# Start-up loads of the activations in column halves, and the placement of depthwise-conv taps in the last pw1 window

A Trainium2 kernel in raw Bass, reviewed for correctness before it was run.

## The reference

~~~python
import math
import jax, jax.numpy as jnp
from jax import lax
import numpy as np
D_MODEL = 2048
BATCH = 1
SEQ = 256
DEPTH = 2
DEC_BATCH = 8
DEC_SEQ = 8
PAST_LEN = 2048
PAGE_SIZE = 128
N_MIXERS = 2
N_CONV_LAYERS = (DEPTH + 1) // 2
N_MLSTM_LAYERS = DEPTH // 2
CONV_WIDTH = 31
CONV_STATE = CONV_WIDTH - 1
N_HEADS = 8
DV_HEAD = D_MODEL // N_HEADS
DQK_HEAD = DV_HEAD // 2
CHUNK = 64
D_FF = -(-8 * D_MODEL // (3 * 256)) * 256
RMS_EPS = 1e-6
LN_EPS = 1e-5
kernel_name = 'hybrid_conformer_conv_mlstm_decoder_step'
def _dense(x, w):
    return jnp.einsum('btd,de->bte', x, w)
def rms_norm(x, g):
    xf = x.astype(jnp.float32)
    y = xf * lax.rsqrt(jnp.mean(xf * xf, axis=-1, keepdims=True) + RMS_EPS)
    return (y * g.astype(jnp.float32)).astype(x.dtype)
def layer_norm(x, g, b):
    xf = x.astype(jnp.float32)
    xc = xf - jnp.mean(xf, axis=-1, keepdims=True)
    var = jnp.mean(xc * xc, axis=-1, keepdims=True)
    y = xc * lax.rsqrt(var + LN_EPS) * g.astype(jnp.float32) + b.astype(jnp.float32)
    return y.astype(x.dtype)
def conv_mixer(x, past_u, w_pw1, b_pw1, w_dw, b_dw, ln_g, ln_b, w_pw2, b_pw2):
    a, g = jnp.split(_dense(x, w_pw1) + b_pw1, 2, axis=-1)
    u = a * jax.nn.sigmoid(g)
    u_full = jnp.concatenate([past_u.astype(u.dtype), u], axis=1)
    y = lax.conv_general_dilated(
        u_full, w_dw[:, None, :], window_strides=(1,), padding='VALID',
        dimension_numbers=('NWC', 'WIO', 'NWC'), feature_group_count=D_MODEL) + b_dw
    y = jax.nn.silu(layer_norm(y, ln_g, ln_b))
    out = _dense(y, w_pw2) + b_pw2
    return out, u_full[:, -CONV_STATE:]
def mlstm_cell(q, k, v, log_i, log_f, C0, n0, m0):
    B, T = q.shape[0], q.shape[1]
    L = math.gcd(T, CHUNK)
    nc = T // L
    def to_chunks(a):
        a = a.reshape((B, nc, L) + a.shape[2:])
        return jnp.swapaxes(jnp.moveaxis(a, 1, 0), 2, 3)
    causal = jnp.tril(jnp.ones((L, L), dtype=bool))
    def step(carry, inp):
        C, n, m = carry
        qb, kb, vb, ib, fb = inp
        b = jnp.cumsum(fb, axis=-1)
        a_inter = b + m[..., None]
        d_intra = b[..., :, None] - b[..., None, :] + ib[..., None, :]
        d_intra = jnp.where(causal, d_intra, -jnp.inf)
        m_t = jnp.maximum(a_inter, jnp.max(d_intra, axis=-1))
        w_inter = jnp.exp(a_inter - m_t)
        s = jnp.einsum('bhtk,bhsk->bhts', qb, kb) * jnp.exp(d_intra - m_t[..., None])
        num = (w_inter[..., None] * jnp.einsum('bhtk,bhkv->bhtv', qb, C)
               + jnp.einsum('bhts,bhsv->bhtv', s, vb))
        den = w_inter * jnp.einsum('bhtk,bhk->bht', qb, n) + jnp.sum(s, axis=-1)
        h = num / jnp.maximum(jnp.abs(den), jnp.exp(-m_t))[..., None]
        m_new = m_t[..., -1]
        g_state = jnp.exp(b[..., -1] + m - m_new)
        g_rows = jnp.exp(b[..., -1:] - b + ib - m_new[..., None])
        kw = kb * g_rows[..., None]
        C_new = g_state[..., None, None] * C + jnp.einsum('bhsk,bhsv->bhkv', kw, vb)
        n_new = g_state[..., None] * n + jnp.sum(kw, axis=2)
        return (C_new, n_new, m_new), h
    (C, n, m), hs = lax.scan(step, (C0, n0, m0), tuple(map(to_chunks, (q, k, v, log_i, log_f))))
    h = jnp.moveaxis(jnp.swapaxes(hs, 2, 3), 0, 1).reshape(B, T, N_HEADS, DV_HEAD)
    return h, C, n, m
def mlstm_mixer(x, C0, n0, m0, w_q, w_k, w_v, w_o, w_i, b_i, w_f, b_f, g_mh, w_out):
    B, T, _ = x.shape
    f32 = jnp.float32
    q = _dense(x, w_q).reshape(B, T, N_HEADS, DQK_HEAD).astype(f32) * (DQK_HEAD ** -0.5)
    k = _dense(x, w_k).reshape(B, T, N_HEADS, DQK_HEAD).astype(f32)
    v = _dense(x, w_v).reshape(B, T, N_HEADS, DV_HEAD).astype(f32)
    log_i = (_dense(x, w_i) + b_i).astype(f32)
    log_f = jax.nn.log_sigmoid((_dense(x, w_f) + b_f).astype(f32))
    o = jax.nn.sigmoid(_dense(x, w_o))
    h, C, n, m = mlstm_cell(q, k, v, log_i, log_f,
                            C0.astype(f32), n0.astype(f32), m0.astype(f32))
    h = h * lax.rsqrt(jnp.mean(h * h, axis=-1, keepdims=True) + RMS_EPS)
    h = h.reshape(B, T, D_MODEL) * g_mh.astype(f32)
    out = _dense(o * h.astype(x.dtype), w_out)
    return out, C.astype(C0.dtype), n.astype(n0.dtype), m.astype(m0.dtype)
def swiglu_ffn(x, w_gate, w_up, w_down):
    return _dense(jax.nn.silu(_dense(x, w_gate)) * _dense(x, w_up), w_down)
def setup_inputs(seed: int = 0) -> dict:
    key = jax.random.key(seed)
    ks = iter(jax.random.split(key, 40))
    def nrm(shape, scale):
        return scale * jax.random.normal(next(ks), shape, jnp.float32)
    D = D_MODEL
    NC, NM = N_CONV_LAYERS, N_MLSTM_LAYERS
    HK = N_HEADS * DQK_HEAD
    HV = N_HEADS * DV_HEAD
    return {
        'x_prompt': nrm((BATCH, SEQ, D), 1.0),
        'x_sample': nrm((DEC_BATCH, DEC_SEQ, D), 1.0),
        'cache_conv': nrm((NC, DEC_BATCH, CONV_STATE, D), 0.5),
        'state_C': nrm((NM, DEC_BATCH, N_HEADS, DQK_HEAD, DV_HEAD), 0.3),
        'state_n': nrm((NM, DEC_BATCH, N_HEADS, DQK_HEAD), 0.3),
        'state_m': nrm((NM, DEC_BATCH, N_HEADS), 0.5),
        'conv_w_pw1': nrm((NC, D, 2 * D), D ** -0.5),
        'conv_b_pw1': nrm((NC, 2 * D), 0.02),
        'conv_w_dw': nrm((NC, CONV_WIDTH, D), CONV_WIDTH ** -0.5),
        'conv_b_dw': nrm((NC, D), 0.02),
        'conv_ln_g': 1.0 + nrm((NC, D), 0.05),
        'conv_ln_b': nrm((NC, D), 0.02),
        'conv_w_pw2': nrm((NC, D, D), D ** -0.5),
        'conv_b_pw2': nrm((NC, D), 0.02),
        'mlstm_w_q': nrm((NM, D, HK), D ** -0.5),
        'mlstm_w_k': nrm((NM, D, HK), D ** -0.5),
        'mlstm_w_v': nrm((NM, D, HV), D ** -0.5),
        'mlstm_w_o': nrm((NM, D, HV), D ** -0.5),
        'mlstm_w_i': nrm((NM, D, N_HEADS), D ** -0.5),
        'mlstm_b_i': -3.0 + nrm((NM, N_HEADS), 0.1),
        'mlstm_w_f': nrm((NM, D, N_HEADS), D ** -0.5),
        'mlstm_b_f': 3.0 + nrm((NM, N_HEADS), 0.1),
        'mlstm_g_norm': 1.0 + nrm((NM, HV), 0.05),
        'mlstm_w_out': nrm((NM, HV, D), HV ** -0.5),
        'ffn_w_gate': nrm((DEPTH, D, D_FF), D ** -0.5),
        'ffn_w_up': nrm((DEPTH, D, D_FF), D ** -0.5),
        'ffn_w_down': nrm((DEPTH, D_FF, D), D_FF ** -0.5),
        'norm_mix_pre': 1.0 + nrm((DEPTH, D), 0.05),
        'norm_mix_post': 1.0 + nrm((DEPTH, D), 0.05),
        'norm_ffn_pre': 1.0 + nrm((DEPTH, D), 0.05),
        'norm_ffn_post': 1.0 + nrm((DEPTH, D), 0.05),
    }
def reference(x_prompt, x_sample, cache_conv, state_C, state_n, state_m,
              conv_w_pw1, conv_b_pw1, conv_w_dw, conv_b_dw, conv_ln_g, conv_ln_b,
              conv_w_pw2, conv_b_pw2,
              mlstm_w_q, mlstm_w_k, mlstm_w_v, mlstm_w_o, mlstm_w_i, mlstm_b_i,
              mlstm_w_f, mlstm_b_f, mlstm_g_norm, mlstm_w_out,
              ffn_w_gate, ffn_w_up, ffn_w_down,
              norm_mix_pre, norm_mix_post, norm_ffn_pre, norm_ffn_post):
    conv_zero = jnp.zeros((BATCH, CONV_STATE, D_MODEL), cache_conv.dtype)
    C_zero = jnp.zeros((BATCH, N_HEADS, DQK_HEAD, DV_HEAD), state_C.dtype)
    n_zero = jnp.zeros((BATCH, N_HEADS, DQK_HEAD), state_n.dtype)
    m_zero = jnp.zeros((BATCH, N_HEADS), state_m.dtype)
    xs = [x_prompt, x_sample]
    conv_new = [[], []]
    C_new, n_new, m_new = [[], []], [[], []], [[], []]
    for i in range(DEPTH):
        j = i // N_MIXERS
        for gi in range(2):
            x = xs[gi]
            h = rms_norm(x, norm_mix_pre[i])
            if i % N_MIXERS == 0:
                past = conv_zero if gi == 0 else cache_conv[j]
                mix, buf = conv_mixer(h, past, conv_w_pw1[j], conv_b_pw1[j], conv_w_dw[j],
                                      conv_b_dw[j], conv_ln_g[j], conv_ln_b[j],
                                      conv_w_pw2[j], conv_b_pw2[j])
                conv_new[gi].append(buf)
            else:
                if gi == 0:
                    C0, n0, m0 = C_zero, n_zero, m_zero
                else:
                    C0, n0, m0 = state_C[j], state_n[j], state_m[j]
                mix, C1, n1, m1 = mlstm_mixer(h, C0, n0, m0, mlstm_w_q[j], mlstm_w_k[j],
                                              mlstm_w_v[j], mlstm_w_o[j], mlstm_w_i[j],
                                              mlstm_b_i[j], mlstm_w_f[j], mlstm_b_f[j],
                                              mlstm_g_norm[j], mlstm_w_out[j])
                C_new[gi].append(C1)
                n_new[gi].append(n1)
                m_new[gi].append(m1)
            x = x + rms_norm(mix, norm_mix_post[i])
            f = swiglu_ffn(rms_norm(x, norm_ffn_pre[i]), ffn_w_gate[i], ffn_w_up[i], ffn_w_down[i])
            xs[gi] = x + rms_norm(f, norm_ffn_post[i])
    return (xs[0], xs[1],
            jnp.stack(conv_new[0]), jnp.stack(conv_new[1]),
            jnp.stack(C_new[0]), jnp.stack(n_new[0]), jnp.stack(m_new[0]),
            jnp.stack(C_new[1]), jnp.stack(n_new[1]), jnp.stack(m_new[1]))
_drawn_inputs = setup_inputs
def setup_inputs(seed=0):
    import zlib
    import numpy as np
    out = dict(_drawn_inputs(seed))
    spreads = {}
    factors = {}
    for name, (base, spread) in spreads.items():
        noise = np.random.default_rng([zlib.crc32(name.encode()), seed]).standard_normal(out[name].shape)
        drawn = base * np.exp(spread * noise) if base else spread * noise
        out[name] = __import__('jax').numpy.asarray(drawn.astype(out[name].dtype))
    for name, factor in factors.items():
        out[name] = (out[name] * factor).astype(out[name].dtype)
    return out
~~~

## The kernel before

This version passed the check below.

Parts that the change does not touch are left out, as marked.

~~~python
from contextlib import ExitStack
import concourse.bass as bass
from concourse import mybir
ALU = mybir.AluOpType
ACT = mybir.ActivationFunctionType
F32 = mybir.dt.float32
F32R = mybir.dt.float32r
P = 128
BIG = -1.0e30
AHEAD = 3
SLOTS = 4
BANKS = 4
class Phase:
    def __init__(self, name, units, groups, dmas):
        self.name, self.units, self.groups, self.dmas = name, units, groups, dmas
def plan(C, FC, H):
    segs = [24, FC - 24]
    ups = lambda l: [Phase(f"up{l}a", C // 2, segs[0] // 2, 2), Phase(f"down{l}a", segs[0] // 2, C // 4, 2),
                     Phase(f"up{l}b", C // 2, segs[1] // 2, 2), Phase(f"down{l}b", segs[1] // 2, C // 4, 2)]
    order = [Phase("pw1", C // 2, C // 2, 2), Phase("pw2", C // 2, C // 4, 2), *ups(0),
             Phase("qkv", C // 2, H, 3), Phase("o", C // 2, C // 4, 3), Phase("out", C // 2, C // 4, 2), *ups(1)]
    unit = group = landed = 0
# ... lines 23 to 41 left out
):
    _, TP, D = x_prompt.shape
    B, L, _ = x_sample.shape
    TS = B * L
    T = TP + TS
    C = D // P
    _, _, H, DK, DV = state_C.shape
    W = conv_w_dw.shape[1]
    TAIL = W - 1
    DFF = ffn_w_gate.shape[2]
    FC = DFF // P
    assert DK == P and DV == 2 * P and TP == 2 * P and TS <= 64 and C == 2 * H
    RMS_EPS, LN_EPS = 1e-6, 1e-5
    phases, n_units, segs = plan(C, FC, H)
    ph = {p.name: p for p in phases}
    UNSPLIT = ph["pw1"].units * ph["pw1"].groups
    follows = {p.name: q for p, q in zip(phases, phases[1:])}
    PREPS = ["pw1", "pw2", "up0a", "qkv", "out", "up1a", "end"]
# ... lines 60 to 65 left out
    POST_K = [3, 5, 7, 9]
    ROOTS = [0, 2, 3, 4, 6, 7, 9, 10, 12, 13]
    LN_VAR = 3
    M_STEPS = 10
    ctx = ExitStack()
    with ctx:
        def sem(name):
            return ctx.enter_context(nc.semaphore(name))
        at = [(nc.sbuf_base + 63) // 64 * 64]
        def sb(name, shape, dt=F32, place=None):
            size = 4
            for n in shape[1:]:
# ... lines 78 to 130 left out
        u_prm = sb("u_prm", [P, C, TAIL + TP], place=here)
        x_rows2 = sb("x_rows2", [TS, D], place=[u_prm_at])
        assert here[0] <= shared_end
        x_rows = sb("x_rows", [P, 2, D], place=[branch_at[0]])
        wdw_rows = sb("wdw_rows", [P, 4, P], place=here)
        u_new = sb("u_new", [P, C, TS], place=here)
# ... lines 137 to 178 left out
        here = [shared_at]
        y_rows = sb("y_rows", [P, 3, D], place=here)
        PS = ctx.enter_context(nc.psum_tensor("PS", [P, 8, 512], F32))
        v_at = {}
        vec_dmas = []
        for k, (name, ap) in enumerate((("mix_pre", norm_mix_pre), ("mix_post", norm_mix_post),
                                        ("ffn_pre", norm_ffn_pre), ("ffn_post", norm_ffn_post))):
            for l in range(2):
                v_at[f"{name}{l}"] = 2 * C * k + C * l
            vec_dmas.append((2 * C * k, 2 * C, 0, ap.rearrange("l (c p) -> (l c) p", p=P)))
        r0 = 0
        for name, ap, n in (("b_pw1", conv_b_pw1, 2 * C), ("b_dw", conv_b_dw, C), ("ln_g", conv_ln_g, C),
                            ("ln_b", conv_ln_b, C), ("b_pw2", conv_b_pw2, C), ("g_mh", mlstm_g_norm, C)):
            v_at[name] = P + r0
            vec_dmas.append((r0, n, 1, ap.rearrange("l (c p) -> (l c) p", p=P)))
            r0 += n
        vec_rows = [P, r0]
        v_at["w_dw"] = 2 * P
        def vec(name, c, n=1):
            return vcol[:, bass.ds(c + v_at[name], n)]
        raw_in = [sem(f"raw_in{s}") for s in range(SLOTS)]
        hi_done, lo_done, units_used = sem("hi_done"), sem("lo_done"), sem("units_used")
        bank_done = sem("bank_done")
        banks_read = sem("banks_read")
        x_in, vec_in, wdw_in, cache_in, gates_in, C0_in = (sem(n) for n in ("x_in", "vec_in", "wdw_in", "cache_in", "gates_in", "C0_in"))
        consts_ready, vec_turned, vec_ready = sem("consts_ready"), sem("vec_turned"), sem("vec_ready")
        x_turned, cache_turned, cache_ready = sem("x_turned"), sem("cache_turned"), sem("cache_ready")
        prep_scaled, pair_scaled, prep_front, prep_act = sem("prep_scaled"), sem("pair_scaled"), sem("prep_front"), sem("prep_act")
        prep_sq, prep_hi, prep_lo, prep_sum = sem("prep_sq"), sem("prep_hi"), sem("prep_lo"), sem("prep_sum")
        stat_sum, stat_root, stat_inv, ln_step = sem("stat_sum"), sem("stat_root"), sem("stat_inv"), sem("ln_step")
        sums_clear = sem("sums_clear")
        br_out, br_sq, br_acc = sem("br_out"), sem("br_sq"), sem("br_acc")
        up_gate, up_silu, up_prod, up_hi, h_ready = (sem(n) for n in ("up_gate", "up_silu", "up_prod", "up_hi", "h_ready"))
        glu_in, glu_sig, glu_out, conv_step, conv_sq, conv_sum, smp_step, smp_out = (
            sem(n) for n in ("glu_in", "glu_sig", "glu_out", "conv_step", "conv_sq", "conv_sum", "smp_step", "smp_out"))
        u_packed, u_turned, u_copied, u_out = sem("u_packed"), sem("u_turned"), sem("u_copied"), sem("u_out")
        gate_mm, row_dve, row_act, row_turned, row_cols, n0_turned = (
            sem(n) for n in ("gate_mm", "row_dve", "row_act", "row_turned", "row_cols", "n0_turned"))
        masks_ready, w_if_ready = sem("masks_ready"), sem("w_if_ready")
        head_rows, tables, scores, kv_turned = sem("head_rows"), sem("tables"), sem("scores"), sem("kv_turned")
        decay_in, decay_exp, qw_ready, qn_ready = sem("decay_in"), sem("decay_exp"), sem("qw_ready"), sem("qn_ready")
        kw_ready, kw_seq_ready, v_ready, prob_ready = sem("kw_ready"), sem("kw_seq_ready"), sem("v_ready"), sem("prob_ready")
        den_done, den_abs, den_max, den_inv, num_done = (sem(n) for n in ("den_done", "den_abs", "den_max", "den_inv", "num_done"))
        inter_done, inter_ready = sem("inter_done"), sem("inter_ready")
        hq_ready, hq_sq, hq_sum, hq_ln, hq_rs, hn_ready = (
            sem(n) for n in ("hq_ready", "hq_sq", "hq_sum", "hq_ln", "hq_rs", "hn_ready"))
        Cp_done, Cp_read, Cs_done, C_new, n_scaled, n_done = (
            sem(n) for n in ("Cp_done", "Cp_read", "Cs_done", "C_new", "n_scaled", "n_done"))
        o_gate = sem("o_gate")
        C_out, Cp_out, m_out, n_turned, n_copied, y_turned, y_copied, y_out, stored = (
            sem(n) for n in ("C_out", "Cp_out", "m_out", "n_turned", "n_copied", "y_turned", "y_copied", "y_out", "stored"))
        def landed(phase, k, s):
            return phase.landed0 + 16 * phase.dmas * (k + 1)
        def bank_of(group):
            return (group % 2) * BANKS
        def wait_bank(eng, p, g, m):
            if m < BANKS - 1:
                eng.wait_ge(bank_done, g * 3 + (3 * p.group0 + m + 1))
            else:
                eng.wait_ge(units_used, g * p.units + (p.unit0 + p.units))
        def acc_count(p, g, m):
            return g * BANKS + (sq_no[p.name] * (C + 1) + 1 + m)
        def out_count(p, g):
            return g * 3 + sq_no[p.name] * 3 * (C // BANKS)
        def weight_dmas(p, g, j, slot):
            pair = lambda ap: ap.rearrange("(k p) n -> p k n", p=P)
            rows2 = lambda w, first: pair(w)[:, first:first + 2, :]
            half = BANKS // 2 * P
            if p.name == "pw1":
                w = rows2(conv_w_pw1[0], 2 * j)
                yield raw[:, slot, :, 0:half], w[:, :, bass.ds(g * half, half)]
                yield raw[:, slot, :, half:2 * half], w[:, :, bass.ds(g * half + D, half)]
            elif p.name[:2] == "up":
                l, s0 = int(p.name[2]), seg_of[p.name[3]] * P
                yield raw[:, slot, :, 0:half], rows2(ffn_w_gate[l], 2 * j)[:, :, bass.ds(g * half + s0, half)]
                yield raw[:, slot, :, half:2 * half], rows2(ffn_w_up[l], 2 * j)[:, :, bass.ds(g * half + s0, half)]
            elif p.name == "qkv":
                yield raw[:, slot, :, 0:P], rows2(mlstm_w_q[0], 2 * j)[:, :, bass.ds(g * P, P)]
                yield raw[:, slot, :, P:2 * P], rows2(mlstm_w_k[0], 2 * j)[:, :, bass.ds(g * P, P)]
                yield raw[:, slot, :, 2 * P:4 * P], rows2(mlstm_w_v[0], 2 * j)[:, :, bass.ds(g * DV, DV)]
            else:
                w, first = {"pw2": (conv_w_pw2[0], 0), "o": (mlstm_w_o[0], 0), "out": (mlstm_w_out[0], 0)}.get(
                    p.name) or (ffn_w_down[int(p.name[4])], seg_of[p.name[5]])
                w = rows2(w, first + 2 * j)[:, :, bass.ds(g * 512, 512)]
                yield raw[:, slot, 0, :], w[:, 0, :]
                if p.dmas == 2:
                    yield raw[:, slot, 1, :], w[:, 1, :]
                else:
                    yield raw[:, slot, 1, 0:256], w[:, 1, 0:256]
                    yield raw[:, slot, 1, 256:512], w[:, 1, 256:512]
        block = ctx.enter_context(nc.Block())
        @block.sync
        def _(sp):
            for t in range(2):
                sp.dma_start(x_rows[:, t, :], x_prompt[0, t * P:(t + 1) * P, :]).then_inc(x_in, 16)
            sp.dma_start(x_rows2[:, :], x_sample.rearrange("b t d -> (b t) d")).then_inc(x_in, 16)
            def load(p, g, j, k_in_phase, n):
                slot = j % SLOTS if p.units % SLOTS == 0 else k_in_phase % SLOTS
                if p is ph["pw1"] or isinstance(n, int) and n < UNSPLIT + SLOTS:
                    if not isinstance(n, int) or n >= SLOTS:
                        sp.wait_ge(units_used, n - (SLOTS - 1))
                else:
                    sp.wait_ge(lo_done, n - (SLOTS - 1 + UNSPLIT))
                for dst, src in weight_dmas(p, g, j, slot):
                    sp.dma_start(dst, src).then_inc(raw_in[slot], 16)
            for p in phases:
                per = 1 if p.units % SLOTS == 0 else 2
                first = 0
                if p.name in ("pw1", "pw2"):
                    for j in range(p.units):
                        load(p, 0, j, j, p.unit0 + j)
                    first = 1
                with sp.Fori(first, p.groups // per) as it:
                    for r in range(per):
                        for j in range(p.units):
                            load(p, it * per + r, j, r * p.units + j, it * (per * p.units) + (p.unit0 + r * p.units + j))
            for k in range(C // 4):
                cols = slice(512 * k, 512 * (k + 1))
                sp.wait_ge(y_copied, 3 * (k + 1))
                for t in range(2):
                    sp.dma_start(y_prompt[0, t * P:(t + 1) * P, cols], y_rows[:, t, cols]).then_inc(y_out, 16)
                sp.dma_start(y_sample.rearrange("b t d -> (b t) d")[:, cols], y_rows[0:TS, 2, cols]).then_inc(y_out, 16)
            sp.wait_ge(y_out, 16 * 3 * (C // 4))
        @block.gpsimd
        def _(pool):
# ... lines 304 to 310 left out
            g.memset(eps[:, 1:2], LN_EPS).then_inc(consts_ready, 1)
            pool.dma_start(cache_rows[:, :, :], cache_conv[0].rearrange("(r b) t d -> (b t) r d", r=2)).then_inc(cache_in, 16)
            pool.dma_start(conv_sample[0, :, 0:TAIL - L, :], cache_conv[0, :, L:TAIL, :]).then_inc(stored, 16)
            def clear_sums(k, *sums):
# ... lines 315 to 318 left out
            def scale_pair(name, j):
                two = slice(2 * j, 2 * j + 2)
                g.tensor_tensor(branch[:, two, :], branch[:, two, :],
                                rp[:, :].rearrange("p (a t) -> p a t", a=1).broadcast_to([P, 2, T]),
                                ALU.mult).then_inc(pair_scaled, 1)
            def sum_prep(name, k_clear):
# ... lines 325 to 332 left out
                for j in range(C // 2):
# ... lines 334 to 336 left out
                    for i in range(2):
# ... lines 338 to 340 left out
                        g.tensor_tensor(accA[:, :], accA[:, :], sq[:, j % 2, i, :], ALU.add).then_inc(prep_sum, 1)
            sum_prep("pw1", 1)
            g.memset(w_if[:, :, :], 0.0).then_inc(w_if_ready, 1)
            pool.wait_ge(w_if_ready, 1)
            with nc.allow_non_contiguous_dma(reason="gate weights and states of a few bytes a row"):
                pool.dma_start(w_if[:, :, 0:H], mlstm_w_i[0].rearrange("(c p) h -> p c h", p=P)).then_inc(gates_in, 16)
                pool.dma_start(w_if[:, :, 32:32 + H], mlstm_w_f[0].rearrange("(c p) h -> p c h", p=P)).then_inc(gates_in, 16)
                pool.dma_start(b_gate[:, 0:1], mlstm_b_i.rearrange("l h -> h l")).then_inc(gates_in, 16)
                pool.dma_start(b_gate[:, 1:2], mlstm_b_f.rearrange("l h -> h l")).then_inc(gates_in, 16)
                pool.dma_start(m0[:, :], state_m[0].rearrange("b h -> h b")).then_inc(gates_in, 16)
            pool.dma_start(n0_rows[:, :], state_n[0].rearrange("b h k -> (b h) k")).then_inc(gates_in, 16)
            g.memset(mask_p[:, :], 0.0)
            g.memset(mask_s[:, :], 0.0)
# ... lines 354 to 374 left out
            with pool.Fori(0, C // 2) as q:
# ... lines 376 to 383 left out
                for j in range(W + 1):
# ... lines 385 to 388 left out
                    if j > 0:
                        done = 2 * j if j < W else 2 * W
                        pool.wait_ge(smp_step, q * steps + done)
                        step(g.tensor_tensor(by_seq(y_pair[:, :, :]), by_seq(prod[:, (j - 1) % 2, :, :]),
                                             wide_(b_pair[:, :], B) if j == 1 else by_seq(y_pair[:, :, :]), ALU.add))
# ... lines 394 to 408 left out
            sum_prep("qkv", 3)
            pool.dma_start(C0[:, :, :], state_C[0, :, 0, :, :].rearrange("b k v -> k b v")).then_inc(C0_in, 16)
            g.memset(qw_seq[:, :, :], 0.0)
            g.memset(keep_row[:, :], 1.0)
# ... lines 413 to 422 left out
            def states(h, last):
# ... lines 424 to 429 left out
                if not last:
                    pool.dma_start(C0[:, :, :], state_C[0, :, bass.ds(h + 1, 1), :, :].rearrange("b h k v -> k (b h) v")).then_inc(C0_in, 16)
            with pool.Fori(0, H - 1) as h:
                states(h, False)
# ... lines 434 to 467 left out
        def _(act):
# ... lines 469 to 549 left out
            for r, n, k, src in vec_dmas:
                act.dma_start(vrows[r:r + n, k, :], src).then_inc(vec_in, 16)
            wdw = conv_w_dw[0].rearrange("j (c p) -> (j c) p", p=P)
            for k in range(4):
                n = min(P, n_wdw - k * P)
                act.dma_start(wdw_rows[0:n, k, :], wdw[k * P:k * P + n, :]).then_inc(wdw_in, 16)
            act.wait_ge(consts_ready, 5)
            act.wait_ge(vec_ready, 1)
# ... lines 558 to 681 left out
        def _(dve):
            v = nc.vector
            done = [None]
            def split(p, quad, slot, n):
                dve.wait_ge(hi_done, n + (1 - UNSPLIT))
                v.tensor_tensor(lo[:, slot, :, :], raw[:, slot, :, :], hi[:, slot, :, :].bitcast(F32),
                                ALU.subtract).then_inc(lo_done, 1)
                done[0] = n + (1 - UNSPLIT)
            def fence():
                dve.wait_ge(lo_done, done[0])
            def wide(t, n=2):
                return t[:, :].rearrange("p (a t) -> p a t", a=1).broadcast_to([P, n, T])
# ... lines 694 to 706 left out
            def clear_acc():
                fence()
                v.memset(acc[:, :], 0.0).then_inc(br_acc, 1)
            def inverse(k, dst, src=None):
                dve.wait_ge(stat_root, ROOTS[k])
                v.reciprocal(dst[:, :], root[:, :]).then_inc(stat_inv, 1)
# ... lines 713 to 728 left out
            def glu_in_part(local, group):
                b = bank_of(group)
                dve.wait_ge(conv_step, local * (2 * W) + 1)
                wait_bank(dve, ph["pw1"], local, 1)
                v.tensor_tensor(tA[:, :, :], PS[:, bass.ds(b, 2), 0:T], wide(rx), ALU.mult)
                wait_bank(dve, ph["pw1"], local, 3)
                v.tensor_tensor(tB[:, :, :], PS[:, bass.ds(b + 2, 2), 0:T], wide(rx), ALU.mult).then_inc(glu_in, 1)
            def glu_out_part(local):
                for i in range(2):
                    c = local * 2 + i
                    dve.wait_ge(glu_sig, local * 2 + (i + 1))
                    v.scalar_tensor_tensor(out=u_prm[:, c, TAIL:TAIL + TP], in0=tA[:, i, 0:TP], scalar=vec("b_pw1", c),
                                           in1=tB[:, i, 0:TP], op0=ALU.add, op1=ALU.mult)
                    last = v.scalar_tensor_tensor(
                        out=u_smp[:, c, :, TAIL:TAIL + L], in0=tA[:, i, TP:T].rearrange("p (b t) -> p b t", b=B),
                        scalar=vec("b_pw1", c), in1=tB[:, i, TP:T].rearrange("p (b t) -> p b t", b=B),
                        op0=ALU.add, op1=ALU.mult)
                last.then_inc(banks_read, 1)
            def conv_taps(local, group, taps):
                if taps[0] == 0:
                    dve.wait_ge(banks_read, group + 1)
                for j in taps:
                    for i in range(2):
                        c = local * 2 + i
                        w_j = vec("w_dw", c + j * C)
                        out, u = branch[:, c, 0:TP], u_prm[:, c, j:j + TP]
                        if j == 0:
                            v.tensor_scalar(out, u, w_j, vec("b_dw", c), ALU.mult, ALU.add).then_inc(conv_step, 1)
                        else:
                            dve.wait_ge(conv_step, local * (2 * W) + (2 * j + i))
                            v.scalar_tensor_tensor(out=out, in0=u, scalar=w_j, in1=out, op0=ALU.mult,
                                                   op1=ALU.add).then_inc(conv_step, 1)
            def conv_before(local, group):
                n = ph["pw1"].units
                step = -(-W // n)
                out = {k: [lambda k=k: conv_taps(local, group, range(k * step, min(W, (k + 1) * step)))] for k in range(n)}
                out[0] = [lambda: glu_in_part(local, group), lambda: glu_out_part(local)] + out[0]
                return out
            def prep_front_part(name, j):
                q = C // 2 * prep_no[name] + j
                two = slice(2 * j, 2 * j + 2)
                if name == "pw1":
                    for c in (2 * j, 2 * j + 1):
                        dve.wait_ge(x_turned, c + 1)
                        last = v.tensor_copy(x[:, c, :], PS[:, 4 + c % 4, 0:T])
                    last.then_inc(prep_front, 1)
                elif name in ("up0a", "qkv", "up1a", "end"):
                    post = {"up0a": "mix_post0", "qkv": "ffn_post0", "up1a": "mix_post1", "end": "ffn_post1"}[name]
                    k = posts.index(name)
                    if j == 0:
                        v.tensor_tensor(branch[:, two, :], branch[:, two, :], wide(rp), ALU.mult).then_inc(prep_scaled, 1)
                        dve.wait_ge(prep_scaled, k + 1)
                    else:
                        dve.wait_ge(pair_scaled, k * (C // 2 - 1) + j)
                    for c in (2 * j, 2 * j + 1):
                        last = v.scalar_tensor_tensor(out=x[:, c, :], in0=branch[:, c, :], scalar=vec(post, c),
                                                      in1=x[:, c, :], op0=ALU.mult, op1=ALU.add)
                    last.then_inc(prep_front, 1)
# ... lines 787 to 793 left out
            def prep_back_part(name, j):
                k = C // 2 * prep_no[name] + j
                dve.wait_ge(prep_hi, k + 1)
                two = slice(2 * j, 2 * j + 2)
                if name in ("pw2", "out"):
                    src = branch if name == "pw2" else hn
                    v.tensor_tensor(xl[:, two, :], src[:, two, :], xh[:, two, :].bitcast(F32), ALU.subtract).then_inc(prep_lo, 1)
                else:
                    pre = {"pw1": "mix_pre0", "up0a": "ffn_pre0", "qkv": "mix_pre1", "up1a": "ffn_pre1"}[name]
                    for c in (2 * j, 2 * j + 1):
                        last = v.scalar_tensor_tensor(out=xl[:, c, :], in0=x[:, c, :], scalar=vec(pre, c),
                                                      in1=xh[:, c, :].bitcast(F32), op0=ALU.mult, op1=ALU.subtract)
                    last.then_inc(prep_lo, 1)
            def preps(name, first=(), then=()):
                n = C // 2
                out = {j: [lambda j=j: prep_back_part(name, j)] if name != "pw1" else [] for j in range(n)}
                if name != "pw1":
                    for j in range(n):
                        out[max(0, j - 1)].insert(0 if j == 0 else len(out[j - 1]), lambda j=j: prep_front_part(name, j))
                out[0] = list(first) + out[0]
                out[n] = out.get(n, []) + list(then)
                return out
            def vec_columns(k):
                dve.wait_ge(vec_turned, k + 1)
                n = P + vec_rows[1] if k == 0 else n_wdw
                at_ = 0 if k == 0 else 2 * P
                v.tensor_copy(vcol[:, at_:at_ + n], PS[:, k, 0:n]).then_inc(vec_ready, 1)
            vec_columns(0)
            first = ph["pw1"]
            for j in range(C // 2):
                prep_front_part("pw1", j)
            vec_columns(1)
            dve.wait_ge(vec_ready, 2)
            def zero_past():
                dve.wait_ge(x_turned, C)
                v.memset(u_prm[:, :, 0:TAIL], 0.0).then_inc(conv_step, 1)
            window(first, 0, split, preps("pw1", then=[zero_past, lambda: inverse(1, rx)]))
            p = first
            dve.wait_ge(cache_ready, C // 2)
            with dve.Fori(1, p.groups - 1) as w:
                done[0] = w * p.units + (p.unit0 + AHEAD - UNSPLIT)
                window(p, w, split, conv_before(w - 1, w + (p.group0 - 1)))
            for w in range(p.groups - 1, p.groups):
                done[0] = w * p.units + (p.unit0 + AHEAD - UNSPLIT)
                window(p, w, split, conv_before(w - 1, w + (p.group0 - 1)))
            p = ph["pw2"]
            def last_conv():
                g = first.groups - 1
                glu_in_part(g, g)
                glu_out_part(g)
                conv_taps(g, g, range(W))
            def ln_stats():
                b = BANKS * ((p.group0 - 1) % 2)
                dve.wait_ge(stat_sum, 2)
                v.tensor_scalar(tA[:, 0, :], PS[:, b, 0:T], 1.0 / D, None, ALU.mult).then_inc(ln_step, 1)
                dve.wait_ge(ln_step, 1)
                v.tensor_tensor(tA[:, 1, :], tA[:, 0, :], tA[:, 0, :], ALU.mult).then_inc(ln_step, 1)
                dve.wait_ge(ln_step, 2)
                v.scalar_tensor_tensor(out=root[:, :], in0=PS[:, b + 1, 0:T], scalar=1.0 / D, in1=tA[:, 1, :],
                                       op0=ALU.mult, op1=ALU.subtract).then_inc(ln_step, 1)
                inverse(2, rp)
            window(p, 0, split, preps("pw2", first=[last_conv, ln_stats], then=[lambda: clear_acc()]))
            def squares_window(p, w):
                return {0: [lambda: add_squares(p, w - 1)]}
            def looped(p, make):
                with dve.Fori(1, p.groups - 1) as w:
                    done[0] = w * p.units + (p.unit0 + AHEAD - UNSPLIT)
                    window(p, w, split, make(w))
                w = p.groups - 1
                done[0] = w * p.units + (p.unit0 + AHEAD - UNSPLIT)
                window(p, w, split, make(w))
            looped(p, lambda w: squares_window(p, w))
# ... lines 866 to 888 left out
            def steps():
                k = [0]
                def link(ins):
                    k[0] += 1
                    ins.then_inc(row_dve, 1)
                    dve.wait_ge(row_dve, k[0])
                f32 = slice(32, 32 + H)
                dve.wait_ge(gate_mm, 1)
                dve.wait_ge(masks_ready, 5)
                v.scalar_tensor_tensor(out=i_row[:, :], in0=PS[0:H, 6, 0:T], scalar=1.0, in1=rx[0:H, :], op0=ALU.mult, op1=ALU.mult)
                link(v.tensor_tensor(f_row[:, :], PS[f32, 6, 0:T], rx[f32, :], ALU.mult))
                v.tensor_scalar(i_row[:, :], i_row[:, :], b_gate[:, 0:1], None, ALU.add)
                link(v.tensor_scalar(f_row[:, :], f_row[:, :], b_gate[:, 1:2], None, ALU.add))
                link(v.tensor_scalar(f_min[:, :], f_row[:, :], 0.0, None, ALU.min))
                link(v.scalar_tensor_tensor(out=f_abs[:, :], in0=f_row[:, :], scalar=-1.0, in1=f_row[:, :], op0=ALU.mult, op1=ALU.max))
                dve.wait_ge(row_act, 2)
# ... lines 905 to 907 left out
                link(v.tensor_tensor_scan(cum_row[:, :], cut_row[:, :], c_row[:, :], 0.0, ALU.add, ALU.max))
                v.tensor_scalar(rows[:, 0:TP], cum_row[:, 0:TP], 0.0, None, ALU.max)
                m0_wide = m0[:, :].rearrange("h (b t) -> h b t", t=1).broadcast_to([H, B, L])
                by_seq = lambda ap: ap.rearrange("h (b t) -> h b t", b=B)
# ... lines 912 to 914 left out
                link(v.tensor_tensor(by_seq(rows[:, T:T + TS]), m0_wide, by_seq(rows[:, TP:T]), ALU.subtract))
                link(v.tensor_scalar(gr_row[:, 0:TP], c_row[:, 0:TP], rows[:, TP - 1:TP], None, ALU.subtract))
                m_last = rows[:, TP + L - 1:T:L].rearrange("h (b t) -> h b t", t=1).broadcast_to([H, B, L])
                link(v.tensor_tensor(by_seq(gr_row[:, TP:T]), by_seq(c_row[:, TP:T]), m_last, ALU.subtract))
# ... lines 919 to 925 left out
            def w_if_scale():
                dve.wait_ge(gates_in, 16 * 6)
                g_pre = vcol[:, v_at["mix_pre1"]:v_at["mix_pre1"] + C].rearrange("p (c n) -> p c n", n=1).broadcast_to([P, C, 40])
                v.tensor_tensor(w_if[:, :, :], w_if[:, :, :], g_pre, ALU.mult).then_inc(w_if_ready, 1)
            w_if_scale()
            def qk_out(h):
                fence()
                v.tensor_scalar(rows_h[:, :], rows[:, :], ident[0:H, bass.ds(h, 1)], None, ALU.mult).then_inc(head_rows, 1)
                wait_bank(dve, ph["qkv"], h, 0)
                v.scalar_tensor_tensor(out=qT[:, :], in0=PS[:, 0, 0:T], scalar=float(DK) ** -0.5, in1=rx[:, :],
# ... lines 936 to 943 left out
            def cell_top(h):
# ... lines 945 to 960 left out
                dve.wait_ge(kv_turned, h + 1)
                v.tensor_scalar(kw[0:TS, 2, :], PS[0:TS, 6, T + TS:T + TS + P], col(gr_tok, 2, TS), None, ALU.mult).then_inc(kw_ready, 1)
                for t in range(2):
                    v.tensor_scalar(kw[:, t, :], PS[:, 4, t * P:(t + 1) * P], col(gr_tok, t), None, ALU.mult)
# ... lines 965 to 1035 left out
        def _(pe):
            mm, turn = nc.tensor.matmul, nc.tensor.transpose
            def unit(p, g_bank, j, slot, quad, n, rhs_hi, rhs_lo):
                if p is ph["pw1"]:
                    pe.wait_ge(raw_in[slot], landed(p, quad, slot))
                else:
                    pe.wait_ge(lo_done, n + (1 - UNSPLIT))
                last_unit = j == p.units - 1
                for m in range(BANKS):
                    out = PS[:, g_bank + m, 0:T]
                    cols = slice(m * P, (m + 1) * P)
                    for kk in range(2):
                        k = 2 * j + kk
                        begin, end = k == 0, last_unit and kk == 1
                        if p is ph["pw1"]:
                            ins = mm(out, raw[:, slot, kk, cols], xg[:, k, :], start=begin, stop=end, skip_group_check=True)
                            continue
                        mm(out, hi[:, slot, kk, cols], rhs_hi[:, k, :], start=begin, stop=False, skip_group_check=True)
                        mm(out, hi[:, slot, kk, cols], rhs_lo[:, k, :], start=False, stop=False, skip_group_check=True)
                        ins = mm(out, lo[:, slot, kk, cols], rhs_hi[:, k, :], start=False, stop=end, skip_group_check=True)
                    if last_unit and m < BANKS - 1:
                        ins.then_inc(bank_done, 1)
                ins.then_inc(units_used, 1)
            def group(p, g, before=None, single=False, rep=0):
                before = before or {}
                glob = g + p.group0
# ... lines 1062 to 1065 left out
                for j in range(p.units):
                    for f in before.get(j, []):
                        f()
                    u = rep * p.units + j
                    n = g * p.units + (p.unit0 + j)
                    unit(p, b, j, u % SLOTS, g * (p.units // SLOTS) + j // SLOTS, n, *rhs)
                for f in before.get(p.units, []):
                    f()
            def phase(p, first=None, single=False):
                start = 0
                if first is not None:
                    group(p, 0, first, single)
                    start = 1
                with pe.Fori(start, p.groups) as g:
                    group(p, g, None, single)
            def sum_over_features(out, src, **kw_):
                return mm(out, ones[:, :], src, skip_group_check=True, **kw_)
            def wait_preps(name, j):
                if name == "pw1":
                    pe.wait_ge(prep_hi, j + 1)
                else:
                    pe.wait_ge(prep_lo, C // 2 * (prep_no[name] - 1) + j + 1)
            def stat_rx(name, g):
                b = BANKS * (g % 2)
                cut = 512 - T
                pe.wait_ge(prep_sum, C * (sq_preps.index(name) + 1))
                sum_over_features(PS[:, b, T:512], accA[:, 0:cut], start=True, stop=True)
                sum_over_features(PS[:, b + 1, T:2 * T - cut], accA[:, cut:T], start=True, stop=True).then_inc(stat_sum, 1)
            def stat_post(no, g):
                pe.wait_ge(br_acc, (no + 1) * (C + 1))
                sum_over_features(PS[:, BANKS * ((g - 1) % 2), 0:T], acc[:, :], start=True, stop=True).then_inc(stat_sum, 1)
            def prep_windows(name, then=()):
                out = {j: [lambda j=j: wait_preps(name, j)] for j in range(C // 2)}
                out[C // 2] = list(then)
                return out
            pe.wait_ge(consts_ready, 5)
            pe.wait_ge(vec_in, 16 * len(vec_dmas))
            for k in range(2):
                ins = turn(PS[:, 0, k * P:k * P + vec_rows[k]], vrows[0:vec_rows[k], k, :], ident[0:vec_rows[k], 0:vec_rows[k]])
            ins.then_inc(vec_turned, 1)
            pe.wait_ge(x_in, 16 * 3)
            for c in range(C):
                if c >= 4:
                    pe.wait_ge(prep_front, (c - 4) // 2 + 1)
                cols = slice(c * P, (c + 1) * P)
                for t in range(2):
                    turn(PS[:, 4 + c % 4, t * P:(t + 1) * P], x_rows[:, t, cols], ident[:, :])
                turn(PS[:, 4 + c % 4, TP:T], x_rows2[:, cols], ident[0:TS, 0:TS]).then_inc(x_turned, 1)
            pe.wait_ge(wdw_in, 16 * 4)
            for k in range(4):
                n = min(P, n_wdw - k * P)
                ins = turn(PS[:, 1, k * P:k * P + n], wdw_rows[0:n, k, :], ident[0:n, 0:n])
            ins.then_inc(vec_turned, 1)
            def cache_turn(j):
                if j == 0:
                    pe.wait_ge(cache_in, 16)
                    pe.wait_ge(prep_front, C // 2)
                if j >= 4:
                    pe.wait_ge(cache_ready, j - 3)
                half = B // 2 * TAIL
                for i in range(2):
                    c = 2 * j + i
                    for r in range(2):
                        ins = turn(PS[:, 4 + j % 4, (2 * i + r) * half:(2 * i + r + 1) * half], cache_rows[:, r, c * P:(c + 1) * P],
                                   ident[0:half, 0:half])
                ins.then_inc(cache_turned, 1)
            p = ph["pw1"]
            before = prep_windows("pw1", [lambda: stat_rx("pw1", 0)])
            for j in range(C // 2):
                before[j].append(lambda j=j: cache_turn(j))
# ... lines 1136 to 1206 left out
            def cell_num(h):
# ... lines 1208 to 1210 left out
                pe.wait_ge(qn_ready, h + 1)
                pe.wait_ge(C0_in, h * 16 + 16)
                def intra(bank, lhs):
                    mm(PS[:, bank, 0:TP], lhs(0, P), prob[:, 0:TP], start=True, stop=False, skip_group_check=True)
# ... lines 1215 to 1284 left out
_INS = ["x_prompt", "x_sample", "cache_conv", "state_C", "state_n", "state_m", "conv_w_pw1", "conv_b_pw1",
# ... lines 1286 to 1289 left out
def kernel(**inputs):
# ... lines 1291 to 1303 left out
    for name in _INS:
        a = np.ascontiguousarray(inputs[name])
        arrays[f"in_{name}"] = a
        args.append(nc.dram_tensor(f"in_{name}", a.shape, mybir.dt.from_np(a.dtype), kind="ExternalInput").ap())
    for name, shape in outs:
        args.append(nc.dram_tensor(f"out_{name}", shape, F32, kind="ExternalOutput").ap())
# ... lines 1310 to 1313 left out
~~~

## The change

The change lets the input transposes start sooner. The rows of x arrive in two column halves, each with its own semaphore, and the second half and the weight stream are held back until the small parameter loads on the Activation queue have begun to land. In the last pw1 window the depthwise taps are packed into the first `p.units - AHEAD` slots, so that VectorE is free for the first pw2 weight splits. Bookkeeping of `done[0]` that pw1 windows do not need is dropped.

~~~diff
--- before.py
+++ after.py
@@ -199,9 +199,10 @@
         raw_in = [sem(f"raw_in{s}") for s in range(SLOTS)]
         hi_done, lo_done, units_used = sem("hi_done"), sem("lo_done"), sem("units_used")
         bank_done = sem("bank_done")
         banks_read = sem("banks_read")
-        x_in, vec_in, wdw_in, cache_in, gates_in, C0_in = (sem(n) for n in ("x_in", "vec_in", "wdw_in", "cache_in", "gates_in", "C0_in"))
+        x_in = [sem("x_in0"), sem("x_in1")]
+        vec_in, wdw_in, cache_in, gates_in, C0_in = (sem(n) for n in ("vec_in", "wdw_in", "cache_in", "gates_in", "C0_in"))
         consts_ready, vec_turned, vec_ready = sem("consts_ready"), sem("vec_turned"), sem("vec_ready")
         x_turned, cache_turned, cache_ready = sem("x_turned"), sem("cache_turned"), sem("cache_ready")
         prep_scaled, pair_scaled, prep_front, prep_act = sem("prep_scaled"), sem("pair_scaled"), sem("prep_front"), sem("prep_act")
         prep_sq, prep_hi, prep_lo, prep_sum = sem("prep_sq"), sem("prep_hi"), sem("prep_lo"), sem("prep_sum")
@@ -268,11 +269,15 @@
                     yield raw[:, slot, 1, 256:512], w[:, 1, 256:512]
         block = ctx.enter_context(nc.Block())
         @block.sync
         def _(sp):
-            for t in range(2):
-                sp.dma_start(x_rows[:, t, :], x_prompt[0, t * P:(t + 1) * P, :]).then_inc(x_in, 16)
-            sp.dma_start(x_rows2[:, :], x_sample.rearrange("b t d -> (b t) d")).then_inc(x_in, 16)
+            for k in range(2):
+                cols = slice(k * D // 2, (k + 1) * D // 2)
+                for t in range(2):
+                    sp.dma_start(x_rows[:, t, cols], x_prompt[0, t * P:(t + 1) * P, cols]).then_inc(x_in[k], 16)
+                sp.dma_start(x_rows2[:, cols], x_sample.rearrange("b t d -> (b t) d")[:, cols]).then_inc(x_in[k], 16)
+                if k == 0:
+                    sp.wait_ge(vec_in, 16)
             def load(p, g, j, k_in_phase, n):
                 slot = j % SLOTS if p.units % SLOTS == 0 else k_in_phase % SLOTS
                 if p is ph["pw1"] or isinstance(n, int) and n < UNSPLIT + SLOTS:
                     if not isinstance(n, int) or n >= SLOTS:
@@ -757,10 +762,9 @@
                         else:
                             dve.wait_ge(conv_step, local * (2 * W) + (2 * j + i))
                             v.scalar_tensor_tensor(out=out, in0=u, scalar=w_j, in1=out, op0=ALU.mult,
                                                    op1=ALU.add).then_inc(conv_step, 1)
-            def conv_before(local, group):
-                n = ph["pw1"].units
+            def conv_before(local, group, n=ph["pw1"].units):
                 step = -(-W // n)
                 out = {k: [lambda k=k: conv_taps(local, group, range(k * step, min(W, (k + 1) * step)))] for k in range(n)}
                 out[0] = [lambda: glu_in_part(local, group), lambda: glu_out_part(local)] + out[0]
                 return out
@@ -830,13 +834,12 @@
             window(first, 0, split, preps("pw1", then=[zero_past, lambda: inverse(1, rx)]))
             p = first
             dve.wait_ge(cache_ready, C // 2)
             with dve.Fori(1, p.groups - 1) as w:
-                done[0] = w * p.units + (p.unit0 + AHEAD - UNSPLIT)
                 window(p, w, split, conv_before(w - 1, w + (p.group0 - 1)))
-            for w in range(p.groups - 1, p.groups):
-                done[0] = w * p.units + (p.unit0 + AHEAD - UNSPLIT)
-                window(p, w, split, conv_before(w - 1, w + (p.group0 - 1)))
+            w = p.groups - 1
+            done[0] = None
+            window(p, w, split, conv_before(w - 1, w + (p.group0 - 1), p.units - AHEAD))
             p = ph["pw2"]
             def last_conv():
                 g = first.groups - 1
                 glu_in_part(g, g)
@@ -1102,10 +1105,11 @@
             pe.wait_ge(vec_in, 16 * len(vec_dmas))
             for k in range(2):
                 ins = turn(PS[:, 0, k * P:k * P + vec_rows[k]], vrows[0:vec_rows[k], k, :], ident[0:vec_rows[k], 0:vec_rows[k]])
             ins.then_inc(vec_turned, 1)
-            pe.wait_ge(x_in, 16 * 3)
             for c in range(C):
+                if c % (C // 2) == 0:
+                    pe.wait_ge(x_in[c // (C // 2)], 16 * 3)
                 if c >= 4:
                     pe.wait_ge(prep_front, (c - 4) // 2 + 1)
                 cols = slice(c * P, (c + 1) * P)
                 for t in range(2):
~~~

## The check

The check is the build for the chip, then a run in the instruction-level simulator with its race detector on. The run must end, and the outputs must be finite and agree with the reference within bounds. The ways it can end:

A. it passes
B. a data race: two accesses to the same memory (SBUF, PSUM or DRAM) that nothing orders, a PSUM bank conflict among them
C. a semaphore race: a wait that different increments can meet, or an increment or clear that is not ordered with a wait and can change what the wait sees
D. deadlock or hang: instructions wait on each other for ever, whether the build finds the cycle, the simulator stops, or the run times out
E. NaN or inf turns up in an output or on the way
F. wrong values: finite, but they differ from the reference by more than the check allows
G. a read of memory that was never written or still holds another tile's data, or an access out of bounds
H. the build refuses the kernel: no space, an operand or instruction that the hardware rules do not allow, or a check of the builder such as low-precision accumulation
I. the chip stops the program with an error

## The review, before the run

Sizes: D = 2048, C = 16, pw1 has 8 units and 8 groups, UNSPLIT = 64, W = 31, AHEAD = 3.

**Semaphore `vec_in` (least trusted).** The new line on SP is `sp.wait_ge(vec_in, 16)`.
- The writers are the loads `act.dma_start(vrows[r:r + n, k, :], src).then_inc(vec_in, 16)`. `vec_dmas` holds 4 + 6 = 10 entries, so the final value is 160.
- In the loop shown, no wait stands between the ten loads, so all can be in flight together.
- The old reader, `pe.wait_ge(vec_in, 16 * len(vec_dmas))`, waits for the full 160, which only all ten completions can produce.
- The new threshold of 16 can be met by any one load, or by pieces of several. The Trainium skill's DMA page says that completion is not FIFO per issuing engine, that each participating engine posts its own +1, and that two DMAs in flight should not share one semaphore for partial waits. The value 16 therefore names no particular load.
- No data depends on this wait. It only delays the second half of x and the weights, so no wrong value follows from it. A detector that demands a determined set of increments behind every wait would still refuse it.
- The visible DMA waits keep to that discipline: `raw_in` has one semaphore per slot with reuse gated, `gates_in` waits for 16 * 6, `wdw_in` for 16 * 4, and `C0_in` has one load at a time. The change itself gives x two semaphores instead of waiting for 48 and then 96 on one. `vec_in` at 16 of 160 is the only visible exception.

**Deadlock through that wait.** The Activation loads shown have no wait in front of them and do not depend on SP. SP resumes and then issues the second x half and the weights. No cycle is visible.

**`x_in[0]`, `x_in[1]`.** Each receives exactly three increments of 16, two for the `x_rows` blocks and one for `x_rows2`. PE waits for 48 on each, at c = 0 and c = 8. Columns 0:1024 serve c = 0..7 and 1024:2048 serve c = 8..15, so each transpose reads landed bytes. Both waits are full counts. The extra semaphore leaves the total near 105.

**DMA shapes.** The halves are 1024 contiguous fp32 per row with the partition dimension outermost. Source and destination slices match. The destinations do not overlap.

**Reuse of `x_rows` and `x_rows2`.** They lie over `branch` and `u_prm`. `zero_past` waits `dve.wait_ge(x_turned, C)` before it writes `u_prm`. VectorE's conv writes into `branch` come later still in its order. A later second half is covered by the same waits.

**PSUM in the transposes.** Bank 4 + c % 4 is still guarded by `prep_front` from c = 4 on. The new wait only adds delay.

**Conv taps.** With n = 5 the step is 7, giving 0–6, 7–13, 14–20, 21–27 and 28–30: all 31 taps once, in order. The looped windows keep n = 8 and step 4. `conv_step` still rises by 62 per local group after the initial 1, and the wait `local * (2 * W) + (2 * j + i)` still names the preceding tap of the same channel. Taps wait only on VectorE's own semaphores, so running them before the splits adds no cross-engine wait. Missing keys 5..7 are harmless, since `squares_window` already returns sparse dictionaries.

**`done[0]`.** In the pw1 windows the old value was negative: 56 + 3 − 64 = −5 at w = 7. The conv parts call no `fence()`. The final pw1 window splits pw2 units 0..2, and `split` then sets `done[0]` to 1, 2, 3. `clear_acc` in the pw2 window finds an integer. The first pw1 window already ran with `None`.

**Numerics and uninitialised reads.** The arithmetic is unchanged, and each x column is waited for before it is read.

Everything closes except the partial wait on `vec_in`. What remains open is whether the detector treats loads of one queue as ordered.

Chances: A 37%, B 2%, C 54%, D 2%, E 0.5%, F 1%, G 1%, H 2%, I 0.5%.

Forecast: C.

## The result

The version failed with a semaphore race.

~~~text
SemaphoreRace: SP (I-135) waits for semaphore $111 vec_in >= 16, which can be met by Activation (I-2599) (incremented it to 16) and also by Activation (I-2604) (incremented it to 96): on hardware the wait may pass after either.
~~~

## The repair

A later version passed the same check. Against the failing version:

~~~diff
--- before.py
+++ after.py
@@ -270,19 +270,19 @@
         block = ctx.enter_context(nc.Block())
         @block.sync
         def _(sp):
             for k in range(2):
                 cols = slice(k * D // 2, (k + 1) * D // 2)
                 for t in range(2):
                     sp.dma_start(x_rows[:, t, cols], x_prompt[0, t * P:(t + 1) * P, cols]).then_inc(x_in[k], 16)
                 sp.dma_start(x_rows2[:, cols], x_sample.rearrange("b t d -> (b t) d")[:, cols]).then_inc(x_in[k], 16)
                 if k == 0:
-                    sp.wait_ge(vec_in, 16)
+                    sp.wait_ge(vec_in, 16 * len(vec_dmas))
             def load(p, g, j, k_in_phase, n):
                 slot = j % SLOTS if p.units % SLOTS == 0 else k_in_phase % SLOTS
                 if p is ph["pw1"] or isinstance(n, int) and n < UNSPLIT + SLOTS:
                     if not isinstance(n, int) or n >= SLOTS:
                         sp.wait_ge(units_used, n - (SLOTS - 1))
                 else:
                     sp.wait_ge(lo_done, n - (SLOTS - 1 + UNSPLIT))
                 for dst, src in weight_dmas(p, g, j, slot):
                     sp.dma_start(dst, src).then_inc(raw_in[slot], 16)
~~~

## Why

**The lines at fault.** The change put `sp.wait_ge(vec_in, 16)` on SP, between the first and second column halves of x. The semaphore is incremented in the Activation queue by `act.dma_start(vrows[r:r + n, k, :], src).then_inc(vec_in, 16)`, once per entry of `vec_dmas`. That list has four norm entries and six vector entries, so ten loads share one semaphore and its final value is 160.

**How the message comes about.** No wait stands inside the printed loop, so all ten loads can be in flight together. Each completed load adds 16. The tool names I-2599, which brought `vec_in` to 16, and I-2604, which brought it to 96 = 6 × 16.

The numbers are five apart and the values five increments apart. If each load takes one instruction number, these are the first and the sixth pass of the loop, the loads of `mix_pre` and `b_dw`. No wait in the code shown orders the sixth completion after the first. Had it finished first, it would have brought the count from 0 to 16 and released SP. The threshold 16 is therefore a wait that different increments can meet, which is what the message says.

A threshold below the total names a particular load only if that load's place in the order of completion, ahead of the loads left uncounted, is fixed. The Trainium skill's page "DMA: Bandwidth & Descriptors" gives no such order: completion is not FIFO per issuing engine, and each participating engine adds its own +1. A count of 16 can even be a mixture of parts of several loads.

**The repair.** Its one changed line is `sp.wait_ge(vec_in, 16 * len(vec_dmas))`. The threshold becomes 160, the sum of the ten increments shown, so every load must have completed and their order no longer matters. PE already waited on the same count in `pe.wait_ge(vec_in, 16 * len(vec_dmas))`, and that wait was in the version that passed before the change.

This cures the race: the wait now has one possible meaning. The price is that SP holds back the second half of x, and the weight loads behind it, until all ten parameter loads have landed instead of about one. What that costs in time is not shown.

Deleting the wait would also remove this race, because the version before the change had no such wait on SP and passed. Deleting it while keeping the rest of the change was not run.

**What has nothing to do with it.** The two `x_in` semaphores, the column slices, PE's wait at `c % (C // 2) == 0`, the new argument of `conv_before` and the changes to `done[0]` all stand unaltered in the repaired version, which passed. The `x_in` waits are full counts: three increments of 16 each, against `16 * 3`.

**What the evidence does not settle.** The tool names the sixth increment as the rival, not the second. The first five entries have 32 rows and the sixth is the first with 16, but no output shown says whether that is the reason. Nor is it shown whether the tool would have listed further pairs.

## On a chip

The early pass can happen on a chip: the skill's DMA page states that completions on one issuing engine are not FIFO and that loads in flight on one semaphore can fill each other's count. No wrong data would follow from this wait, judging by the code: the version before the change passed without it, and PE's read of `vrows` has its own wait for all 160. Only the moment at which SP goes on would vary.

## The review in hindsight

The review was right. The step that decided it was to count the writers of `vec_in`, ten loads with a final value of 160 and no wait between them, and to set the new threshold of 16 against that. It then separated the two questions properly: no data hangs on the wait, yet the increments that satisfy it are not determined.

Comparing the line with the kernel's other DMA waits supported the forecast, since `vec_in` at 16 of 160 was the only visible partial count with several loads in flight.

The doubt it kept, whether loads of one queue count as ordered, left 37% on a pass. The DMA page it had already cited answers that for the hardware; how the checker models it was not known before the run.

## What to carry to other kernels

When a change adds a wait on a semaphore that several DMAs increment, add the increments that have already landed to all those that can be in flight at that point and compare the sum with the threshold. A threshold that falls among the increments of DMAs in flight together names no particular one of them, even when all of them were issued in order by one engine. Wait for the full count, or give the load that matters its own semaphore. The rule holds for a wait that only paces the issuing of other loads: this one failed the check although no data depended on it.
